# A change to a kernel

A Trainium2 kernel in raw Bass. Each change is traced through the code before it is run; then its result is given, and at the end why.

## The inputs

From the reference program:

~~~python
D_MODEL = 1024
BATCH = 1
SEQ = 2048
DEPTH = 1
CHUNK = 64
Q_BLOCK = 128
EPS = 1e-6
NEG_INF = -1e30
ATT_HEADS = 8
ATT_KV_HEADS = 2
ATT_HEAD_DIM = 64
ATT_Q_WIDTH = ATT_HEADS * ATT_HEAD_DIM
ATT_KV_WIDTH = ATT_KV_HEADS * ATT_HEAD_DIM
IDX_HEADS = 8
IDX_DIM = 32
TOPK_MAX = 256
ROPE_THETA = 500000.0
ROPE_FRACTION = 4
MLSTM_HEADS = 4
MLSTM_HEAD_DIM = 128
MLSTM_WIDTH = MLSTM_HEADS * MLSTM_HEAD_DIM
CONV_WIDTH = 4
N_GROUPS = 4
EXPERTS_PER_GROUP = 8
N_EXPERTS = N_GROUPS * EXPERTS_PER_GROUP
TOP_K_EXPERTS = 2
D_EXPERT = 512
MOE_BLOCK = 128
SPLIT_SIZES = (ATT_Q_WIDTH, ATT_KV_WIDTH, ATT_KV_WIDTH,
               IDX_HEADS * IDX_DIM, IDX_DIM, IDX_HEADS,
               MLSTM_WIDTH, MLSTM_WIDTH, MLSTM_WIDTH, MLSTM_WIDTH,
               MLSTM_HEADS, MLSTM_HEADS,
               D_MODEL, D_MODEL)
D_IN_PROJ = sum(SPLIT_SIZES)
kernel_name = 'hybrid_dsa_mlstm_hmoe_block'
~~~

The reference program's inputs, by name, type and shape:

~~~text
x: float32 [1, 2048, 1024]
positions: int32 [1, 2048]
g_norm_mix: float32 [1, 1024]
w_in: float32 [1, 1024, 5168]
g_q_att: float32 [1, 64]
g_k_att: float32 [1, 64]
w_conv_mlstm: float32 [1, 4, 1024]
b_conv_mlstm: float32 [1, 1024]
b_igate: float32 [1, 4]
b_fgate: float32 [1, 4]
g_norm_mlstm_out: float32 [1, 512]
w_proj_att: float32 [1, 512, 1024]
w_proj_mlstm: float32 [1, 512, 1024]
w_out: float32 [1, 1024, 1024]
g_norm_moe: float32 [1, 1024]
w_router_group: float32 [1, 1024, 4]
b_router_group: float32 [1, 4]
w_router_expert: float32 [1, 1024, 32]
b_router_expert: float32 [1, 32]
w_exp_gate: float32 [1, 32, 1024, 512]
w_exp_up: float32 [1, 32, 1024, 512]
w_exp_down: float32 [1, 32, 512, 1024]
~~~

## The kernel

This version passes the check below. Parts that the changes do not touch are left out, as marked.

~~~python
import math
from contextlib import ExitStack
import concourse.bass as bass
from concourse import mybir
import numpy as np
F32 = mybir.dt.float32
F32R = mybir.dt.float32r
BF16 = mybir.dt.bfloat16
I32 = mybir.dt.int32
U32 = mybir.dt.uint32
ALU = mybir.AluOpType
ACT = mybir.ActivationFunctionType
AX = mybir.AxisListType
P = 128
SEQ, DM = 2048, 1024
NT = SEQ // P
KT = DM // P
NCH = SEQ // 512
# ... lines 19 to 21 left out
AH, AKV, AD = 8, 2, 64
# ... lines 23 to 28 left out
W_A = AH * AD + 2 * AKV * AD + IH * ID + ID + IH
# ... lines 30 to 41 left out
class Steps:
    def __init__(self, eng, sem):
        self.eng, self.sem, self.done, self.at, self.k = eng, sem, 0, 0, 0
    def __call__(self, ins):
        ins.then_inc(self.sem, 1)
        self.k += 1
        self.eng.wait_ge(self.sem, self.at + (self.done + self.k))
    def body(self, at):
        self.at, self.k = at, 0
    def end(self, trips, per):
        assert self.k == per, (self.k, per)
        self.done, self.at, self.k = self.done + trips * per, 0, 0
class Prog:
# ... lines 55 to 65 left out
    def semaphores(self, c, prefix="", from_start=""):
# ... lines 67 to 70 left out
        def sem(name):
            held.append(nc.alloc_semaphore(prefix + name))
            if name in first:
                nc.gpsimd.sem_inc(held[-1], START)
            return held[-1]
# ... lines 76 to 90 left out
def merge_and_output(pg, LG, BI):
# ... lines 92 to 98 left out
    with ExitStack() as c:
        sb = lambda n, s, d=F32: c.enter_context(nc.sbuf_tensor("o_" + n, s, d))
        sem = pg.semaphores(c, "o_")
# ... lines 102 to 125 left out
        (consts, setup, sum_in, rec_ok, rec_st, rec_in, n_ok, yh, yl, ph, pl, wh, wl) = (sem(n) for n in (
            "consts", "setup", "sum_in", "rec_ok", "rec_st", "rec_in", "normed", "y_hi_ok", "y_lo_ok", "p_hi_ok", "p_lo_ok", "w_hi_ok", "w_lo_ok"))
# ... lines 128 to 132 left out
        def _(sp):
# ... lines 134 to 155 left out
            def inverses(g):
# ... lines 157 to 160 left out
                for z in range(2):
                    sp.dma_start(REC[z * AD:(z + 1) * AD, :, :], rec_d[z::2, g * W:(g + 1) * W].partition_broadcast(AD)).then_inc(rec_in, 16)
# ... lines 163 to 221 left out
        def _(act):
            def proj_weights(u):
# ... lines 224 to 227 left out
                nc.scalar.copy(p_hi[:, b, :, :], PR[:, b, :, :]).then_inc(ph, 1)
            def rows(g, at):
                for x in at:
# ... lines 231 to 237 left out
                    nc.scalar.copy(y_hi[:, k, :], REC[:, k, :] if k < 4 else YR[:, k - 4, :]).then_inc(yh, 1)
            def merged(u):
# ... lines 240 to 243 left out
                nc.scalar.copy(m_hi[:, m, :], MR[:, u % 2, :]).then_inc(mh, 1)
            def transposed(t):
                for z in range(2):
# ... lines 247 to 249 left out
                    nc.scalar.copy(XT[:, 4 * z:4 * z + 4, :], pt[:, :, :]).then_inc(xt_ok, 1)
# ... lines 251 to 263 left out
            for g in range(NGRP):
                for m in range(KT):
# ... lines 266 to 272 left out
                    if g == 0:
                        act.wait_ge(w_in[m % 2], 16 * (m // 2 + 1))
                        nc.scalar.copy(w_hi[:, m, :], X[:, m % 2, :]).then_inc(wh, 1)
# ... lines 276 to 285 left out
        def _(dve):
            v = nc.vector
            def proj_weights(u):
# ... lines 289 to 292 left out
                v.tensor_tensor(p_lo[:, b, :, :], PR[:, b, :, :], p_hi[:, b, :, :].bitcast(F32), ALU.subtract).then_inc(pl, 1)
# ... lines 294 to 298 left out
            def rows(g, at):
                for x in at:
# ... lines 301 to 305 left out
                    v.tensor_tensor(y_lo[:, k, :], raw, y_hi[:, k, :].bitcast(F32), ALU.subtract).then_inc(yl, 1)
# ... lines 307 to 318 left out
            def merged(u):
# ... lines 320 to 323 left out
                v.tensor_tensor(m_lo[:, m, :], MR[:, u % 2, :], m_hi[:, m, :].bitcast(F32), ALU.subtract).then_inc(ml, 1)
# ... lines 325 to 346 left out
            for g in range(NGRP):
                for m in range(KT):
# ... lines 349 to 353 left out
                    if g == 0:
                        dve.wait_ge(wh, m + 1)
                        v.tensor_tensor(w_lo[:, m, :], X[:, m % 2, :], w_hi[:, m, :].bitcast(F32), ALU.subtract).then_inc(wl, 1)
# ... lines 357 to 430 left out
def route_and_experts(pg, LG, BI):
# ... lines 432 to 435 left out
    with ExitStack() as c:
        sb = lambda n, s, d=F32: c.enter_context(nc.sbuf_tensor("e_" + n, s, d))
        sem = pg.semaphores(c, "e_", "y_ps ya_ok yv_ok")
# ... lines 439 to 455 left out
        at = 0
        def carve(*shape):
            nonlocal at
            size = math.prod(shape)
            at += size
            axes = " ".join("abcd"[:len(shape)])
            return room[:, at - size:at].rearrange(f"p ({axes}) -> p {axes}", **dict(zip("abcd", shape)))
# ... lines 463 to 468 left out
        assert at <= XBUF * DM
# ... lines 470 to 479 left out
        (r_set, own, ex_in, ex_ok, cnt_in, cnt_ps, ef_in, ef_ps, be_ok, hot_ok, blk_ok, row_ok, tab_ps, tab_ok) = (sem("r_" + n) for n in (
            "set", "own", "ex_in", "ex_ok", "cnt_in", "cnt_ps", "ef_in", "ef_ps", "be_ok", "hot_ok", "blk_ok", "row_ok", "tab_ps", "tab_ok"))
# ... lines 482 to 498 left out
        def _(sp):
            def load_gate_up(e, cond, last=None):
                for u in range(KT):
                    if last is not None:
# ... lines 503 to 506 left out
            def load_down(e, cond, last=None):
                for k in range(KH):
                    if last is not None:
# ... lines 510 to 522 left out
            with sp.Fori(1, NBLK) as n:
                with sp.If(n < used):
                    before, this, after = expert(n - 1), expert(n), expert(n + 1)
                    load_gate_up(after, dict(cond=after != this), n)
                    load_down(this, dict(cond=this != before), n - 1)
# ... lines 528 to 603 left out
        def _(pe):
# ... lines 605 to 612 left out
            for s in range(2 * NT):
                if s % NT == 0:
                    pe.wait_ge(row_ok, s // NT + 1)
# ... lines 616 to 668 left out
        def _(act):
# ... lines 670 to 673 left out
            for u in range(EARLY):
                act.wait_ge(w_in[u], 32)
                nc.scalar.copy(w_hi[:, u, :], raw[:, u, :]).then_inc(gh, 1)
# ... lines 677 to 679 left out
            def rows(n):
                act.wait_ge(xt_ps, n + 1)
                act.wait_ge(gu_ps, n * KT)
                nc.scalar.copy(x_hi[:, :, :], psX[:, :, :]).then_inc(xh_ok, 1)
            def gate_up_weights(n, lo, hi, first=False):
                for u in range(lo, hi):
# ... lines 686 to 688 left out
                    nc.scalar.copy(w_hi[:, u, :], raw[:, u, :]).then_inc(gh, 1)
# ... lines 690 to 693 left out
            def down_operands(n):
                act.wait_ge(ht_ps, n + 1)
                act.wait_ge(y_ps, n + START)
                nc.scalar.copy(h_hi[:, :, :], psH[:, :, :]).then_inc(hh_ok, 1)
                for k in range(KH):
                    act.wait_ge(w_in[KT + k], 16 * n + 16)
                    nc.scalar.copy(w_hi[:, KT + k, :], raw[:, KT + k, :]).then_inc(dh, 1)
            def result(n):
                act.wait_ge(y_ps, n + 1 + START)
                act.wait_ge(y_st, 16 * n + PRIMED)
                nc.scalar.copy(Y[:, 0:512], psY[:, 0:512]).then_inc(ya_ok, 1)
            act.wait_ge(xt_ps, 1)
            nc.scalar.copy(x_hi[:, :, :], psX[:, :, :]).then_inc(xh_ok, 1)
# ... lines 707 to 732 left out
        def _(dve):
# ... lines 734 to 751 left out
            v.tensor_tensor(ge, groups, gm[:, :, :].broadcast_to([P, NT, NG]), ALU.subtract).then_inc(ex_in, 1)
# ... lines 753 to 758 left out
            v.tensor_tensor(df[:, :, :], m2[:, :, :], m1[:, :, :], ALU.subtract).then_inc(ex_in, 1)
# ... lines 760 to 779 left out
            s(v.tensor_scalar(nb[:, :], nb[:, :], MAGIC, None, ALU.subtract))
            s(v.tensor_scalar(nb[:, 0:1], nb[:, 0:1], 1.0, None, ALU.max))
            s(v.tensor_tensor_scan(be[:, :], nb[:, :], nb[:, :], 0.0, ALU.add, ALU.bypass))
            s(v.tensor_tensor(bs[:, 0, :], be[:, :], nb[:, :], ALU.subtract))
# ... lines 784 to 791 left out
            s(v.tensor_scalar(BLf[:, :, :], BLf[:, :, :], MAGIC, MAGIC, ALU.add, ALU.subtract))
            v.tensor_tensor(hot, BLf[:, :, :].broadcast_to([P, 2 * NT, NBLK]), cf[:, :, 0:NBLK].broadcast_to([P, 2 * NT, NBLK]), ALU.is_equal).then_inc(hot_ok, 1)
            s(v.scalar_tensor_tensor(out=ROWf[:, :, :], in0=BLf[:, :, :], scalar=-float(P), in1=SLf[:, :, :], op0=ALU.mult, op1=ALU.add))
            for k in range(2):
                part = slice(k * NT, (k + 1) * NT)
                v.tensor_tensor(in_row[:, part, :], ROWf[:, part, :].broadcast_to([P, NT, P]), cf[:, :, :].broadcast_to([P, NT, P]), ALU.is_equal
                                ).then_inc(row_ok, 1)
# ... lines 799 to 808 left out
            for u in range(EARLY):
                dve.wait_ge(gh, u + 1)
                v.tensor_tensor(w_lo[:, u, :], raw[:, u, :], w_hi[:, u, :].bitcast(F32), ALU.subtract).then_inc(gl, 1)
            used, end = blocks_in_use(dve)
            def rows(n):
                dve.wait_ge(xh_ok, n + 1)
                nc.vector.tensor_tensor(x_lo[:, :, :], psX[:, :, :], x_hi[:, :, :].bitcast(F32), ALU.subtract).then_inc(xl_ok, 1)
            def gate_up_weights(n, lo, hi):
                for u in range(lo, hi):
                    dve.wait_ge(gh, n * KT + (u + 1))
                    nc.vector.tensor_tensor(w_lo[:, u, :], raw[:, u, :], w_hi[:, u, :].bitcast(F32), ALU.subtract).then_inc(gl, 1)
# ... lines 820 to 823 left out
            def down_operands(n):
                dve.wait_ge(hh_ok, n + 1)
                nc.vector.tensor_tensor(h_lo[:, :, :], psH[:, :, :], h_hi[:, :, :].bitcast(F32), ALU.subtract).then_inc(hl_ok, 1)
                for k in range(KH):
                    dve.wait_ge(dh, n * KH + (k + 1))
                    nc.vector.tensor_tensor(w_lo[:, KT + k, :], raw[:, KT + k, :], w_hi[:, KT + k, :].bitcast(F32), ALU.subtract).then_inc(dl, 1)
# ... lines 830 to 883 left out
def project_head(pg, h_hi, h_lo, w_raw, w_hi, w_lo):
    nc, i = pg.nc, pg.i
    proj = pg.dram("projT", (CT * P, SEQ))
    qh_d, kh_d = pg.dram("q_parts", (2, AH * AD, SEQ)), pg.dram("k_parts", (2, AKV * AD, SEQ))
    iqh_d, ikh_d = pg.dram("iq_parts", (2, IH * ID, SEQ)), pg.dram("ik_parts", (2, ID, SEQ))
    v_d = pg.dram("v", (P, NT, AKV, AD))
    iw_d = pg.dram("iw", (P, NT, IH))
    with ExitStack() as c:
        sem = pg.semaphores(c)
        w_v = i["w_in"].rearrange("(k p) n -> p k n", p=P)
        head_operands(pg, c, sem, h_hi, h_lo, w_v, w_raw, w_hi, w_lo)
def head_operands(pg, c, sem, h_hi, h_lo, w_v, w_raw, w_hi, w_lo):
    nc, i = pg.nc, pg.i
    sb = lambda n, s, d=F32: c.enter_context(nc.sbuf_tensor("a_" + n, s, d))
# ... lines 898 to 900 left out
    turn_a, turn_i, same = sb("turn_heads", [P, P]), sb("turn_index", [P, P]), sb("same_head", [P, P])
# ... lines 902 to 936 left out
    def _(sp):
# ... lines 938 to 941 left out
        def store(u):
            tile, q = ORDER[u // NCH], u % NCH
            if u >= ROPED:
                sp.wait_ge(aux_ok, u + 9)
                sp.dma_start(pg.d["v"][:, 4 * q:4 * q + 4, :, :], T1[:, u % 2, :].rearrange("p (t v d) -> p t v d", v=AKV, d=AD)).then_inc(v_st[u % 2], 16)
# ... lines 947 to 973 left out
        for b in range(2):
            sp.dma_start(gains[b * AD:(b + 1) * AD, 0:1], i["g_q_att"].rearrange("(d o) -> d o", o=1)).then_inc(loads, 16)
            sp.dma_start(gains[b * AD:(b + 1) * AD, 1:2], i["g_k_att"].rearrange("(d o) -> d o", o=1)).then_inc(loads, 16)
# ... lines 977 to 998 left out
    def _(pool):
# ... lines 1000 to 1005 left out
        for tile, d, half in ((turn_i, ID, 4), (turn_a, AD, 8)):
# ... lines 1007 to 1013 left out
        own(nc.gpsimd.memset(same[0:AD, 0:AD], 1.0))
        nc.gpsimd.memset(same[AD:P, AD:P], 1.0).then_inc(setup, 1)
# ... lines 1016 to 1086 left out
    def _(act):
        def weights(m):
# ... lines 1089 to 1091 left out
            nc.scalar.copy(w_hi[:, m % 2, :, :], w_raw[:, :, :]).then_inc(wh_ok, 1)
        def take(u):
# ... lines 1094 to 1109 left out
            else:
                nc.scalar.copy(X[:, u % 3, :], ps[:, u % 4, :]).then_inc(x_ok, 1)
                act.wait_ge(x_ok, u + 1)
                act.sem_inc(ev_ok, 1)
        def tables(first):
            for a in range(first, first + 8):
                act.wait_ge(aux_ps, a + 1)
                nc.scalar.copy(TAB[:, a // 4, cols(a % 4)], aux[:, a % 2, :]).then_inc(aux_ok, 1)
        def other(u):
            act.wait_ge(aux_ps, u + 9)
            q = u % NCH
            if u < KEY:
                nc.scalar.copy(IWs[:, 4 * q:4 * q + 4, :], aux[:, u % 2, :].rearrange("p (t n) -> p t n", n=P)[:, :, ID:ID + IH]).then_inc(aux_ok, 1)
            elif u < ROPED:
                nc.scalar.activation(SQ[:, u % 3, :], aux[:, u % 2, :], ACT.Sqrt, bias=eps[:, :], scale=1.0 / AD).then_inc(aux_ok, 1)
            else:
# ... lines 1126 to 1128 left out
                nc.scalar.copy(T1[:, u % 2, :], aux[:, u % 2, :]).then_inc(aux_ok, 1)
        def high(u):
# ... lines 1131 to 1133 left out
            nc.scalar.copy(HI[:, u % 2, :], T1[:, u % 2, :]).then_inc(hi_ok, 1)
# ... lines 1135 to 1142 left out
        def turned(t):
            for h, ks in halves(t):
                act.wait_ge(tr_done, h + 1)
                nc.scalar.copy(h_hi[:, ks, t * P:(t + 1) * P], aux[:, h % 2, :].rearrange("p (k n) -> p k n", n=P)).then_inc(hi_done, 1)
# ... lines 1147 to 1178 left out
    def _(dve):
        v = nc.vector
        own = Steps(dve, own_v)
        def weights(m):
            dve.wait_ge(wh_ok, m + 1)
            v.tensor_tensor(w_lo[:, m % 2, :, :], w_raw[:, :, :], w_hi[:, m % 2, :, :].bitcast(F32), ALU.subtract).then_inc(wl_ok, 1)
        def expand(a):
            table, q = a // 4, a % 4
            src, d, half, step = ((cos, ID, 4, 2), (sin, ID, 4, 2), (cos, AD, 8, 1), (sin, AD, 8, 1))[table]
# ... lines 1188 to 1212 left out
        def low(u):
# ... lines 1214 to 1216 left out
            v.tensor_tensor(LO[:, u % 2, :], T1[:, u % 2, :], HI[:, u % 2, :].bitcast(F32), ALU.subtract).then_inc(lo_ok, 1)
# ... lines 1218 to 1226 left out
        def turned(t):
            for h, ks in halves(t):
                dve.wait_ge(hi_done, h + 1)
                at = slice(t * P, (t + 1) * P)
                v.tensor_tensor(h_lo[:, ks, at], aux[:, h % 2, :].rearrange("p (k n) -> p k n", n=P), h_hi[:, ks, at].bitcast(F32), ALU.subtract).then_inc(lo_done, 1)
# ... lines 1232 to 1245 left out
        v.tensor_scalar(gains[:, 0:1], gains[:, 0:1], AD ** -0.5, None, ALU.mult)
# ... lines 1247 to 1253 left out
        own(v.tensor_scalar(K, K, MAGIC, None, ALU.subtract))
        own(v.tensor_scalar(KH, K, 1 / 2048, MAGIC, ALU.mult, ALU.add))
        own(v.tensor_scalar(KH, KH, MAGIC, 2048.0, ALU.subtract, ALU.mult))
        own(v.tensor_tensor(KL, K, KH, ALU.subtract))
# ... lines 1258 to 1309 left out
def tail_and_index(pg, h_hi, h_lo, w_raw, w_hi, w_lo):
# ... lines 1311 to 1314 left out
    with ExitStack() as c:
        sb = lambda n, s, d=F32: c.enter_context(nc.sbuf_tensor("x_" + n, s, d))
        sem = pg.semaphores(c, "x_")
        out_t = sb("out", [P, 2, 512])
        IK, IQ, IW = sb("ik", [P, SEQ], F32R), sb("iq", [P, 2, IH, P], F32R), sb("iw", [P, NT, IH])
        S, R, G = sb("score", [P, 4, SEQ]), sb("relu", [P, 2, 1024]), sb("above", [P, SEQ], BF16)
# ... lines 1321 to 1344 left out
        def _(sp):
            def load(m):
                at, w = cols(m)
                if m > READY:
                    sp.wait_ge(wl_ok, m - READY)
                sp.dma_start(w_raw[:, :, 0:w], w_v[:, :, at:at + w]).then_inc(w_in, 16)
            def store(u):
                at, w = cols(u // NCH)
                sp.wait_ge(ev_ok, u + 1)
                sp.dma_start(proj[at:at + w, (u % NCH) * 512:(u % NCH + 1) * 512], out_t[0:w, u % 2, :]).then_inc(stored[u % 2], 16)
# ... lines 1355 to 1373 left out
        def _(pool):
# ... lines 1375 to 1389 left out
            for z in (cnt, need, thr):
                nc.gpsimd.memset(z[:, :], 1.0 if z is thr else 0.0)
# ... lines 1392 to 1406 left out
        def _(pe):
# ... lines 1408 to 1427 left out
            def z(k):
                n, h, lo, hi = SCORE_STEPS[k]
                x = BLOCKS.index(n)
# ... lines 1431 to 1464 left out
        def _(act):
            pace, state = Pace(), [0, 0]
            def weights(m):
# ... lines 1468 to 1470 left out
                nc.scalar.copy(w_hi[:, m % 2, :, 0:w], w_raw[:, :, 0:w]).then_inc(wh_ok, 1)
            def out(u):
                w = cols(u // NCH)[1]
                act.wait_ge(unit_ok, u + 1)
                if u >= 2:
                    act.wait_ge(stored[u % 2], 16 * (u // 2))
                nc.scalar.copy(out_t[0:w, u % 2, :], ps[0:w, u % 4, :]).then_inc(ev_ok, 1)
# ... lines 1478 to 1530 left out
        def _(dve):
# ... lines 1532 to 1534 left out
            def weights(m):
                w = cols(m)[1]
                dve.wait_ge(wh_ok, m - READY + 1)
                v.tensor_tensor(w_lo[:, m % 2, :, 0:w], w_raw[:, :, 0:w], w_hi[:, m % 2, :, 0:w].bitcast(F32), ALU.subtract).then_inc(wl_ok, 1)
# ... lines 1539 to 1549 left out
            for g, quad in enumerate(QUADS):
                for j, n in quad:
# ... lines 1552 to 1568 left out
                    own(v.memset(S[0:AD, j, W - AD:W], NEG))
# ... lines 1570 to 1640 left out
def attend_and_recur(pg):
# ... lines 1642 to 1647 left out
    m_d, wi_d, dec_d = pg.dram("m_neg_rows", (RW, P)), pg.dram("inter_rows", (RW, P)), pg.dram("decay_rows", (1, RW))
    end_d, car_d = pg.dram("chunk_ends", (RW, 2)), pg.dram("chunk_carry", (RW, 2))
    R4, E1, HALO = AH // AKV, MD + 1, CONV - 1
    KS_SCALE = MD ** -0.5
    AHEAD, RING = 4, 6
    STEPS = [(n, v) for n in range(NT) for v in range(AKV)]
    FIRST = [sum(n + 1 for n, _ in STEPS[:s]) for s in range(len(STEPS) + 1)]
    FLAT = FIRST[-1]
    at_nm, at_st, at = {0: 0}, {}, 1
    for s, (n, v) in enumerate(STEPS):
        for j in range(n + 1):
            at_st[s, j], at = at, at + 1
            if j == 0 and s + 1 < len(STEPS):
                at_nm[s + 1], at = at, at + 1
    def parts(n):
        return [(a, min(width(n), a + 512)) for a in range(0, width(n), 512)]
    LOG = [R4 * len(parts(n)) for n, _ in STEPS]
    def due(s, j):
        return LOG[s + AHEAD] * (j + 1) // (STEPS[s][0] + 1) if s + AHEAD < len(STEPS) else 0
    CHUNK0, PERIOD, NKC = 32, 15, 4
    UNITS_AT = [1 + 5 * m // 2 if q == 0 else CHUNK0 + 4 * PERIOD * (q - 1) - 11 + 7 * m for q in range(4) for m in range(2 * MH)]
    def chunk_at(f, off):
        c, r = divmod(f - CHUNK0 - off, PERIOD)
# ... lines 1671 to 1676 stand in the diff
        return FIRST.index(f - off) - 1 if f - off in FIRST[1:] else None
    with ExitStack() as c:
        sb = lambda n, s, d=F32: c.enter_context(nc.sbuf_tensor("t_" + n, s, d))
        sem = pg.semaphores(c, "t_")
        idb, mxp = sb("ident_b", [P, P], BF16), sb("max_part", [P, 2, R4, 4])
        KS, K2 = sb("k", [P, AKV, SEQ], F32R), sb("k_shift", [P, AKV, SEQ], F32R)
        Q, Q2 = sb("q", [P, 4, AH, P], F32R), sb("q_shift", [P, 4, AH, P], F32R)
        MB = sb("mask", [P, 4, SEQ], BF16)
# ... lines 1685 to 1691 stand in the diff
        nmx = sb("neg_max", [P, RING, R4])
        PT = sb("probT", [P, 3, 512])
        L = c.enter_context(nc.psum_tensor("t_L", [P, 3, 512], F32))
        ST = c.enter_context(nc.psum_tensor("t_ST", [P, 2, 512], F32))
        O = c.enter_context(nc.psum_tensor("t_O", [P, R4, P], F32))
        B2 = c.enter_context(nc.psum_tensor("t_B2", [P, 2, 512], F32))
        sum_in, rec_ok, rec_st = sem("sum_in"), sem("rec_ok"), sem("rec_st")
        gF, gI, ge, gl, gb, gd, gc, gM = (sb("g_" + n, [RW, P]) for n in ("F", "I", "e", "l", "b", "d", "cm", "M"))
        gW = sb("g_W", [RW, 4, P])
        bi, bf, one = (sb("g_" + n, [RW, 1]) for n in ("bi", "bf", "one"))
        ends, car, gx, gdec = sb("g_ends", [RW, 2]), sb("g_car", [RW, 2]), sb("g_x", [RW, 1]), sb("g_dec", [RW, 1])
        E4, C4, C2 = sb("g_E4", [MH, NT, 2]), sb("g_C4", [MH, NT + 1]), sb("g_C2", [MH, NT, 2])
        COL = sb("g_cols", [P, 4, MH, NT])
        U, TH = sb("v_U", [P, 3, HALO + 512]), sb("v_T", [P, 2, 512])
        wt, bt = sb("v_w", [P, CONV, 2 * MH]), sb("v_b", [P, 2 * MH])
        CAUS = sb("m_caus", [P, P])
        QW, AR, MP, KW, T1, T2, SQ = (sb("m_" + n, [P, MH, P]) for n in ("QW", "AR", "PT", "KW", "T1", "T2", "SQ"))
        VO, CN, N1 = (sb("m_" + n, [P, MH, E1]) for n in ("VO", "CN", "N1"))
        den, rec, ss, ms, rs, nw, sc = (sb("m_" + n, [P, MH]) for n in ("den", "rec", "ss", "ms", "rs", "nw", "sc"))
        magic = sb("m_magic", [P, MH], I32)
        SUM = sb("sums", [P, NGRP - 1, 32])
        hv = lambda z: z.rearrange("p (a b) n -> p a b n", b=2)
        wide = B2[:, :, :].rearrange("p a (b n) -> p a b n", b=2)[:, :, :, 0:E1]
        setup, idf_ok, idb_ok, row_ok = (sem(n) for n in ("setup", "idf_ok", "idb_ok", "row_ok"))
        k_in = [sem(f"k_in{q}") for q in range(NKC)]
        v_in = [sem(f"v_in{q}") for q in range(NKC)]
# ... lines 1718 to 1725 stand in the diff
        c_st = [sem(f"u_stored{b}") for b in range(3)]
        pad, y0_ok, tap_ok, th_ok, cy_ok = (sem("u_" + n) for n in ("pad", "y0_ok", "tap_ok", "th_ok", "out_ok"))
        x_in = [sem(f"m_x_in{b}") for b in range(2)]
        ym_st = [sem(f"m_stored{b}") for b in range(2)]
        (m_in, m_set, qw_ok, ar_ok, e_ok, s_ps, mp_ok, kw_ok, v_ps, vo_ok, n_ps, n1_ok, sq_ok, cs_ok, u_ps, cn_ok, t1_ok, h_ok, yt_ps, ym_ok) = (
            sem("m_" + n) for n in ("in", "set", "qw_ok", "ar_ok", "e_ok", "s_ps", "pt_ok", "kw_ok", "v_ps", "v_ok", "n_ps", "n1_ok", "sq_ok",
                                    "scaled_ok", "u_ps", "cn_ok", "t1_ok", "h_ok", "y_ps", "ym_ok"))
        block = c.enter_context(nc.Block())
        def queries(n):
            return pg.d["q_parts"].rearrange("s (h d) n -> s d h n", d=AD)[:, :, :, n * P:(n + 1) * P]
        def mask_loads(n):
            return 16 * (n // 4 if n % 4 < 2 else n // 4 + 1)
        def units_before(b, j):
            return len([k for k in range(j) if k % 3 == b])
        @block.sync
        def _(sp):
            def load(n):
                src = queries(n)
                for k in range(2):
                    sp.dma_start(Q[k * AD:(k + 1) * AD, n % 4, :, :].bitcast(F32), src[0]).then_inc(q_in[n % 4], 16)
                sp.dma_start(Q2[0:AD, n % 4, :, :].bitcast(F32), src[1]).then_inc(q_in[n % 4], 16)
                if n >= 2:
                    sp.dma_start(MB[:, n % 4, 0:width(n)], pg.d["mask"][n][:, 0:width(n)]).then_inc(mk_in[n % 4], 16)
# ... lines 1749 to 1751 left out
                    sp.wait_ge(tap_ok, j - 2)
                lo = max(0, q * 512 - HALO)
                sp.dma_start(U[:, b, HALO - (q * 512 - lo):HALO + 512], pg.d["projT"][C_MQK + m * P:C_MQK + (m + 1) * P, lo:(q + 1) * 512]
                             ).then_inc(u_in[b], 16)
            def store_unit(j):
                m, q, b = j % (2 * MH), j // (2 * MH), j % 3
                sp.wait_ge(cy_ok, j + 1)
                sp.dma_start(qk_d[m][:, q * 512:(q + 1) * 512], CY[:, b, :]).then_inc(c_st[b], 16)
            def load_chunk(k):
                b, at = k % 2, slice(k * P, (k + 1) * P)
                if k >= 2:
                    sp.wait_ge(ym_ok, k - 1)
                for s in range(3):
                    sp.wait_ge(c_st[s], 16 * units_before(s, 2 * MH * (k // 4 + 1)))
                for z in range(2):
                    sp.dma_start(X[:, b, z, :, :], qk_d[z * MH:(z + 1) * MH, :, at].rearrange("h p n -> p h n")).then_inc(x_in[b], 16)
                for z, row in ((2, C_MV), (3, C_MO)):
                    sp.dma_start(X[:, b, z, :, :], pg.d["projT"][row:row + MH * MD, at].rearrange("(h p) n -> p h n", p=P)).then_inc(x_in[b], 16)
                for to, rows in ((MN, m_d), (WI, wi_d)):
                    sp.dma_start(to[:, b, :, :], rows.rearrange("(h c) n -> c h n", c=NT)[k].partition_broadcast(P)).then_inc(x_in[b], 16)
            def load_keys(q):
                part = slice(q * 512, (q + 1) * 512)
                keys = pg.d["k_parts"].rearrange("s (v d) n -> s d v n", d=AD)[:, :, :, part]
# ... lines 1775 to 1782 stand in the diff
                load_unit(j)
            load(3)
            load_keys(1)
            sp.dma_start(GN[:, :, :].rearrange("p h n -> p (h n)"), i["g_norm_mlstm_out"].partition_broadcast(P)).then_inc(m_in, 16)
# ... lines 1787 to 1792 stand in the diff
                if f == 6:
                    sp.wait_ge(g_dma, 16)
                    sp.dma_start(E4[:, :, :], end_d.rearrange("(h c) k -> h c k", c=NT)).then_inc(g_dma, 16)
                if f == 9:
                    sp.wait_ge(g_w, 2)
                    sp.dma_start(car_d.rearrange("(h c) k -> h c k", c=NT), C2[:, :, :]).then_inc(g_dma, 16)
                if f == 11:
                    sp.wait_ge(g_dma, 48)
                    sp.dma_start(car[:, :], car_d).then_inc(g_dma, 16)
                if f == 17:
                    sp.wait_ge(g_w, 3)
                    sp.wait_ge(g_ex, 6)
                    sp.dma_start(m_d, gM[:, :]).then_inc(g_dma, 16)
                    sp.dma_start(wi_d, gW[:, 1, :]).then_inc(g_dma, 16)
                    sp.dma_start(dec_d.rearrange("o r -> r o"), gdec[:, :]).then_inc(g_dma, 16)
                if f == 20:
                    sp.wait_ge(g_dma, 112)
                    sp.dma_start(DEC[:, :, :].rearrange("p h c -> p (h c)"), dec_d[0].partition_broadcast(P)).then_inc(m_in, 16)
                j = unit_at(f, 4)
                if j is not None:
                    store_unit(j)
                    if j + 3 < len(UNITS_AT):
                        load_unit(j + 3)
# ... lines 1816 to 1822 left out
                if k is not None:
                    sp.wait_ge(ym_ok, k + 1)
                    sp.dma_start(ym_d[:, :, k * P:(k + 1) * P], YM[:, k % 2, :, :]).then_inc(ym_st[k % 2], 16)
            def store(s):
                n, v = STEPS[s]
                sp.wait_ge(ou_ok, s + 1)
                for k in range(2):
                    sp.dma_start(y_d[k * AD:(k + 1) * AD, 2 * v:2 * v + 2, n * P:(n + 1) * P],
                                 OU[0:AD, s % 3, k::2, :]).then_inc(y_st[s % 3], 16)
                sp.dma_start(sum_d[v * R4:(v + 1) * R4, n * P:(n + 1) * P].rearrange("(o h) n -> o h n", o=1), OU[AD:AD + 1, s % 3, :, :]
                             ).then_inc(y_st[s % 3], 16)
            for f in range(FLAT + 20):
                s = ended(f, 1)
                if s is not None:
# ... lines 1837 to 1853 left out
        @block.gpsimd
        def _(pool):
            g = nc.gpsimd
            own = Steps(pool, setup)
            rows = lambda at: pg.d["projT"][at:at + MH, :].rearrange("h (c n) -> (h c) n", n=P)
            pool.dma_start(gI[:, :], rows(C_IF)).then_inc(g_in, 16)
            pool.dma_start(gF[:, :], rows(C_IF + MH)).then_inc(g_in, 16)
            pool.dma_start(bi[:, :], i["b_igate"]).then_inc(g_in, 16)
            pool.dma_start(bf[:, :], i["b_fgate"]).then_inc(g_in, 16)
            pool.dma_start(wt[:, :, :], i["w_conv_mlstm"]).then_inc(c_in, 16)
            pool.dma_start(bt[:, :], i["b_conv_mlstm"]).then_inc(c_in, 16)
            identity(nc, pool, idb[:, :], idb_ok)
            identity(nc, pool, idf[:, :], idf_ok)
            pool.wait_ge(idb_ok, 2)
            pool.wait_ge(idf_ok, 2)
            g.memset(one[:, :], 1.0)
            g.memset(C4[:, 0:1], 0.0)
            own(g.memset(U[:, :, 0:HALO], 0.0))
            pool.sem_inc(pad, 1)
            for n in range(2):
                own(g.memset(MB[:, n, 0:width(n)], 0.0))
                own(g.memset(MB[0:AD, n, width(n) - AD:width(n)], NEG))
            pool.sem_inc(mk_set, 1)
# ... lines 1877 to 1883 stand in the diff
                    pool.wait_ge(st_ok, at_nm[s - RING] + 1)
# ... lines 1885 to 1891 stand in the diff
                    if k:
                        pool.wait_ge(n_ps, k)
                    g.tensor_tensor(QW[:, :, :], X[:, k % 2, 0], WI[:, k % 2], ALU.mult).then_inc(qw_ok, 1)
                k = chunk_at(f, 7)
                if k is not None:
                    pool.wait_ge(n_ps, k + 1)
                    if k:
                        pool.wait_ge(cn_ok, k)
                    else:
                        pool.wait_ge(m_in, 32)
                    g.tensor_tensor(CN[:, :, :], CN[:, :, :], DEC[:, :, k:k + 1].broadcast_to([P, MH, E1]), ALU.mult).then_inc(cs_ok, 1)
                k = chunk_at(f, 11)
                if k is not None:
                    pool.wait_ge(t1_ok, k + 1)
                    if k:
                        pool.wait_ge(yt_ps, k)
                    g.tensor_tensor(T2[:, :, :], T1[:, :, :], GN[:, :, :], ALU.mult).then_inc(h_ok, 1)
# ... lines 1909 to 1914 stand in the diff
            own(g.memset(CAUS[:, :], 0.0))
            own(g.affine_select(out=CAUS[:, :], in_=CAUS[:, :], compare_op=ALU.is_ge, fill=NEG, base=0,
                                pattern=[[1, P]], channel_multiplier=-1))
            g.memset(magic[:, :], 0x5F3759DF)
            g.memset(VO[:, :, MD:E1], 1.0)
            g.memset(CN[:, :, :], 0.0).then_inc(m_set, 1)
# ... lines 1921 to 1926 stand in the diff
            for f in range(FLAT, FLAT + 20):
                side(f)
        @block.tensor
        def _(pe):
            made = 0
            def logits(s, x):
                n, v = STEPS[s]
                h, (lo, hi) = v * R4 + x // len(parts(n)), parts(n)[x % len(parts(n))]
                if x == 0 and v == 0:
                    pe.wait_ge(q_in[n % 4], 48 * (n // 4 + 1))
                if n == lo // P and v == 0:
                    pe.wait_ge(k_in[lo // 512], 48)
                if made >= 3:
                    pe.wait_ge(mx_ok, made - 2)
                nc.tensor.matmul(L[:, made % 3, 0:hi - lo], Q[:, n % 4, h, :], KS[:, v, lo:hi], start=True, stop=True).then_inc(l_ok, 1)
            def shift_row(s):
                u = at_nm[s]
                pe.wait_ge(d_ok, s + 1)
                if u >= 2:
                    pe.wait_ge(p_ok, u - 1)
                nc.tensor.matmul(ST[:, u % 2, :], ROW[:, :], D[:, s % RING, :, :].rearrange("p h n -> p (h n)"),
                                 start=True, stop=True).then_inc(st_ok, 1)
            def logits_t(s, j):
                n, v = STEPS[s]
                u = at_st[s, j]
                if j == 0:
                    pe.wait_ge(p_ok, at_nm[s] + 1)
                    if v == 0:
                        if n >= 2:
                            pe.wait_ge(mk_in[n % 4], mask_loads(n))
# ... lines 1957 to 1966 stand in the diff
                nc.tensor.matmul(o, MB[:, n % 4, keys], idb[:, :].unsqueeze(1).broadcast_to([P, R4, P]), start=False, stop=False)
# ... lines 1968 to 1977 stand in the diff
                    pe.wait_ge(g_ex, 6)
                    for z in range(4):
                        last = nc.tensor.transpose(B2[:, 0, z * RW:(z + 1) * RW], gW[:, z, :], idf[0:RW, 0:RW])
                    last.then_inc(g_tr, 1)
                k = chunk_at(f, 15)
                if k is not None:
                    pe.wait_ge(h_ok, k + 1)
                    pe.wait_ge(cn_ok, k + 1)
                    for h in range(MH):
                        last = nc.tensor.transpose(B2[:, 1, h * P:(h + 1) * P], T2[:, h, :], idf[:, :])
                    last.then_inc(yt_ps, 1)
                k = chunk_at(f, 0)
                if k is not None:
                    pe.wait_ge(x_in[k % 2], 96 * (k // 2 + 1))
                    if k:
                        pe.wait_ge(cn_ok, k)
                    else:
                        pe.wait_ge(g_ev, 1)
                    for h in range(MH):
                        last = nc.tensor.matmul(B2[:, 0, h * P:(h + 1) * P], X[:, k % 2, 1, h, :], X[:, k % 2, 0, h, :], start=True, stop=True)
                    last.then_inc(s_ps, 1)
                k = chunk_at(f, 2)
                if k is not None:
# ... lines 2001 to 2006 left out
                if k is not None:
                    pe.wait_ge(mp_ok, k + 1)
                    for h in range(MH):
                        last = nc.tensor.transpose(B2[:, 0, h * P:(h + 1) * P], X[:, k % 2, 2, h, :], idf[:, :])
                    last.then_inc(v_ps, 1)
                k = chunk_at(f, 6)
                if k is not None:
                    pe.wait_ge(kw_ok, k + 1)
                    pe.wait_ge(vo_ok, k + 1)
                    pe.wait_ge(qw_ok, k + 1)
                    pe.wait_ge(m_set, 1)
                    for h in range(MH):
                        o = wide[:, h // 2, h % 2, :]
                        nc.tensor.matmul(o, QW[:, h, :], CN[:, h, :], start=True, stop=False)
                        last = nc.tensor.matmul(o, MP[:, h, :], VO[:, h, :], start=False, stop=True)
                    last.then_inc(n_ps, 1)
                k = chunk_at(f, 9)
                if k is not None:
                    pe.wait_ge(n1_ok, k + 1)
                    for h in range(MH):
                        last = nc.tensor.matmul(wide[:, h // 2, h % 2, :], KW[:, h, :], VO[:, h, :], start=True, stop=True)
                    last.then_inc(u_ps, 1)
            for s in range(AHEAD):
                for x in range(LOG[s]):
                    logits(s, x)
                    made += 1
# ... lines 2033 to 2053 stand in the diff
        def _(act):
            a = nc.scalar
            def shift_row(s):
                n, v = STEPS[s]
                act.wait_ge(st_ok, at_nm[s] + 1)
                a.copy(Q2[AD:P, n % 4, v * R4:(v + 1) * R4, :],
                       ST[AD:P, at_nm[s] % 2, :].rearrange("p (h n) -> p h n", n=P)).then_inc(p_ok, 1)
            def side(f):
                if f == 1:
                    act.wait_ge(setup, 1)
                    act.wait_ge(own_s, 2)
                    a.activation(ge[:, :], gl[:, :], ACT.Exp, scale=-1.0).then_inc(g_ex, 1)
                    act.wait_ge(g_ex, 1)
                    a.activation(gl[:, :], ge[:, :], ACT.Ln, bias=one[:, :]).then_inc(g_ex, 1)
                if f == 15:
                    act.wait_ge(g_w, 3)
                    for z in range(1, 4):
                        a.activation(gW[:, z, :], gW[:, z, :], ACT.Exp).then_inc(g_ex, 1)
                    a.activation(gdec[:, :], gdec[:, :], ACT.Exp).then_inc(g_ex, 1)
                j = unit_at(f, 0)
                if j is not None:
                    m, b = j % (2 * MH), j % 3
                    if j == 0:
# ... lines 2077 to 2083 left out
                if j is not None:
# ... lines 2085 to 2087 left out
                    a.activation(TH[:, j % 2, :], CY[:, j % 3, :], ACT.Tanh).then_inc(th_ok, 1)
                k = chunk_at(f, -3)
                if k is not None:
                    act.wait_ge(ar_ok, k + 1)
                    a.activation(AR[:, :, :], AR[:, :, :], ACT.Exp).then_inc(e_ok, 1)
                    act.wait_ge(x_in[k % 2], 96 * (k // 2 + 1))
                    a.activation(X[:, k % 2, 3], X[:, k % 2, 3], ACT.Tanh, scale=0.5).then_inc(e_ok, 1)
                k = chunk_at(f, 4)
                if k is not None:
                    act.wait_ge(v_ps, k + 1)
                    act.wait_ge(m_set, 1)
                    if k:
                        act.wait_ge(u_ps, k)
                    a.copy(VO[:, :, 0:MD], B2[:, 0, :].rearrange("p (h n) -> p h n", n=P)).then_inc(vo_ok, 1)
                k = chunk_at(f, 7)
                if k is not None:
                    act.wait_ge(n_ps, k + 1)
                    if k:
                        act.wait_ge(t1_ok, k)
                    a.copy(hv(N1[:, :, :]), wide).then_inc(n1_ok, 1)
                    act.wait_ge(n1_ok, k + 1)
                    a.activation(den[:, :], N1[:, :, MD], ACT.Abs).then_inc(sq_ok, 1)
                    a.activation(SQ[:, :, :], N1[:, :, 0:MD], ACT.Square).then_inc(sq_ok, 1)
# ... lines 2111 to 2133 stand in the diff
                side(f)
        @block.vector
        def _(dve):
            v_ = nc.vector
            own = Steps(dve, own_s)
            seen = 0
            def maximum(s, x, seen):
                n, v = STEPS[s]
                if v == 0 and x == 0:
                    if n >= 2:
                        dve.wait_ge(mk_in[n % 4], mask_loads(n))
                    else:
                        dve.wait_ge(mk_set, 1)
                h, p = divmod(x, len(parts(n)))
                lo, hi = parts(n)[p]
                dve.wait_ge(l_ok, seen + 1)
                if seen >= 3:
                    dve.wait_ge(mx_ok, seen - 2)
                v_.tensor_tensor_reduce(junk[:, seen % 3, 0:hi - lo], L[:, seen % 3, 0:hi - lo], MB[:, n % 4, lo:hi], 1.0, -3e38,
                                        ALU.add, ALU.max, mxp[:, s % 2, h, p:p + 1]).then_inc(mx_ok, 1)
            def negated(s, seen):
                dve.wait_ge(mx_ok, seen)
                v_.tensor_reduce(nmx[:, s % RING, :], mxp[:, s % 2, :, 0:len(parts(STEPS[s][0]))], AX.X, ALU.max, negate=True).then_inc(nm_ok, 1)
            def side(f):
# ... lines 2158 to 2166 left out
                if f == 2:
                    dve.wait_ge(g_ex, 2)
                    own(v_.tensor_tensor(gF[:, :], gF[:, :], gl[:, :], ALU.subtract))
                    own(v_.tensor_tensor_scan(gb[:, :], gF[:, :], gF[:, :], 0.0, ALU.add, ALU.bypass))
                    own(v_.tensor_tensor(gd[:, :], gI[:, :], gb[:, :], ALU.subtract))
# ... lines 2172 to 2179 left out
                if f == 14:
                    dve.wait_ge(g_dma, 64)
                    own(v_.tensor_scalar(gM[:, :], gc[:, :], car[:, 0:1], None, ALU.max))
                    own(v_.tensor_tensor(gx[:, :], ends[:, 0:1], car[:, 1:2], ALU.subtract))
# ... lines 2184 to 2196 left out
                if j is not None:
# ... lines 2198 to 2206 left out
                if j is not None:
# ... lines 2208 to 2211 left out
                if k is not None:
# ... lines 2213 to 2221 left out
                if k is not None:
# ... lines 2223 to 2229 left out
                if k is not None:
# ... lines 2231 to 2237 left out
                if k is not None:
# ... lines 2239 to 2244 left out
                if k is not None:
# ... lines 2246 to 2253 left out
                    own(v_.tensor_tensor(rs[:, :].bitcast(I32), magic[:, :], rs[:, :].bitcast(I32), ALU.subtract))
                k = chunk_at(f, 9)
                if k is not None:
# ... lines 2257 to 2265 left out
                if k is not None:
# ... lines 2267 to 2274 left out
            for s, (n, v) in enumerate(STEPS):
                x = 0
                for j in range(n + 1):
# ... lines 2278 to 2285 left out
                    side(FIRST[s] + j)
            for f in range(FLAT, FLAT + 20):
                side(f)
def build(nc, ins, out):
    pg = Prog(nc, ins)
    pg.out = out
# ... lines 2292 to 2300 left out
    with ExitStack() as c:
        LG, BI = c.enter_context(nc.sbuf_tensor("logits", [P, NT, NG + NE], F32)), c.enter_context(nc.sbuf_tensor("router_bias", [P, 1, NG + NE], F32))
        c.enter_context(nc.sbuf_tensor("to_512_bytes", [P, 120], F32))
# ... lines 2304 to 2317 left out
~~~

## The check

Each version is built for the chip and then run in the instruction-level simulator with its race detector on. The run must end, and the outputs must be finite and agree with the reference within bounds. A version can fail by a data race, a semaphore race, a deadlock, NaN or inf, wrong values, a read of memory that it has not written, or a refusal by the build. The simulator fills memory that was never written with NaN and refuses most reads of bytes that still belong to an earlier tile.

## Change 1, to the kernel above

~~~diff
--- before.py
+++ after.py
@@ -1671,6 +1671,8 @@
         return c if r == 0 and 0 <= c < NT else None
     def unit_at(f, off):
         return UNITS_AT.index(f - off) if f - off in UNITS_AT else None
+    V_AT = (3, 28, 60)
+    SPLIT_AT = (8, 40, 80)
     def sums(d, g):
         return d[:, g * 512:(g + 1) * 512].rearrange("h (a b) -> h a b", b=32)
     def ended(f, off):
@@ -1685,7 +1687,9 @@
         X, MN, WI = sb("m_X", [P, 2, 4, MH, P]), sb("m_MN", [P, 2, MH, P]), sb("m_WI", [P, 2, MH, P])
         CY, YM, GN = sb("v_Y", [P, 3, 512]), sb("m_Y", [P, 2, MH, P]), sb("m_gain", [P, MH, MD])
         OU, DEC = sb("out", [AD + 1, 3, R4, P]), sb("m_DEC", [P, MH, NT])
-        V = sb("v", [P, NT, AKV, AD + 1])
+        VR = sb("v", [P, 4, AKV, AD])
+        VH, VL = sb("v_hi", [P, NT, AKV, AD + 1], F32R), sb("v_lo", [P, NT, AKV, AD], F32R)
+        PH, PL = sb("probT_hi", [P, 3, 512], F32R), sb("probT_lo", [P, 3, 512], F32R)
         D, ROW = sb("diag_max", [P, RING, R4, P], F32R), sb("to_row", [P, P], F32R)
         idf = sb("ident", [P, P])
         junk = sb("junk", [P, 3, 512], BF16)
@@ -1718,8 +1722,8 @@
         q_in = [sem(f"q_in{b}") for b in range(4)]
         mk_in = [sem(f"mask_in{b}") for b in range(4)]
         y_st = [sem(f"y_stored{b}") for b in range(3)]
-        mk_set, l_ok, mx_ok, nm_ok, d_ok, st_ok, p_ok, pv_ok, ou_ok = (sem(n) for n in (
-            "mask_set", "l_ok", "mx_ok", "nm_ok", "d_ok", "st_ok", "p_ok", "pv_ok", "out_ok"))
+        mk_set, l_ok, mx_ok, nm_ok, d_ok, st_ok, p_ok, ph_ok, pl_ok, pv_ok, ou_ok, vh_ok, vl_ok = (sem(n) for n in (
+            "mask_set", "l_ok", "mx_ok", "nm_ok", "d_ok", "st_ok", "p_ok", "p_hi_ok", "p_lo_ok", "pv_ok", "out_ok", "v_hi_ok", "v_lo_ok"))
         g_w, g_ex, g_tr, g_ev, g_dma, own_s = (sem("g_" + n) for n in ("w", "ex", "tr", "ev", "dma", "own"))
         g_in, c_in, taps = pg.sw_sem("t_g_in"), pg.sw_sem("t_u_in"), sem("u_taps_ok")
         u_in = [sem(f"u_in{b}") for b in range(3)]
@@ -1775,8 +1779,12 @@
                 for k in range(2):
                     sp.dma_start(KS[k * AD:(k + 1) * AD, :, part].bitcast(F32), keys[k]).then_inc(k_in[q], 16)
                 sp.dma_start(K2[0:AD, :, part].bitcast(F32), keys[0]).then_inc(k_in[q], 16)
-                sp.dma_start(V[:, 4 * q:4 * q + 4, :, 0:AD], pg.d["v"][:, 4 * q:4 * q + 4]).then_inc(v_in[q], 16)
+            def load_values(q):
+                if q:
+                    sp.wait_ge(vl_ok, q)
+                sp.dma_start(VR[:, :, :, :], pg.d["v"][:, 4 * q:4 * q + 4]).then_inc(v_in[q], 16)
             load_keys(0)
+            load_values(0)
             load(1)
             load(2)
             for j in range(3):
@@ -1787,6 +1795,8 @@
             def side(f):
                 if f in (28, 60):
                     load_keys(2 + f // 60)
+                if f in V_AT:
+                    load_values(V_AT.index(f) + 1)
                 if f == 4:
                     sp.wait_ge(g_w, 1)
                     sp.dma_start(end_d, ends[:, :]).then_inc(g_dma, 16)
@@ -1877,7 +1887,7 @@
             own(g.memset(ROW[:, :].bitcast(F32), 0.0))
             own(g.memset(ROW[:, AD:AD + 1].bitcast(F32), 1.0))
             own(g.memset(K2[AD:AD + 1, :, 0:512].bitcast(F32), 1.0))
-            g.memset(V[:, :, :, AD:AD + 1], 1.0).then_inc(row_ok, 1)
+            g.memset(VH[:, :, :, AD:AD + 1].bitcast(F32), 1.0).then_inc(row_ok, 1)
             def diagonal(s):
                 pool.wait_ge(nm_ok, s + 1)
                 if s >= RING:
@@ -1885,7 +1895,17 @@
                 for h in range(R4):
                     last = g.tensor_scalar(D[:, s % RING, h, :], idf[:, :], nmx[:, s % RING, h:h + 1], None, ALU.mult)
                 last.then_inc(d_ok, 1)
+            def values_low(q):
+                pool.wait_ge(vh_ok, q + 1)
+                g.tensor_tensor(VL[:, 4 * q:4 * q + 4, :, :], VR[:, :, :, :], VH[:, 4 * q:4 * q + 4, :, 0:AD].bitcast(F32), ALU.subtract).then_inc(vl_ok, 1)
+            def probabilities_low(f):
+                pool.wait_ge(ph_ok, f + 1)
+                if f >= 3:
+                    pool.wait_ge(pv_ok, f - 2)
+                g.tensor_tensor(PL[:, f % 3, :], PT[:, f % 3, :], PH[:, f % 3, :].bitcast(F32), ALU.subtract).then_inc(pl_ok, 1)
             def side(f):
+                if f in SPLIT_AT:
+                    values_low(SPLIT_AT.index(f) + 1)
                 k = chunk_at(f, -4)
                 if k is not None:
                     pool.wait_ge(x_in[k % 2], 96 * (k // 2 + 1))
@@ -1909,6 +1929,8 @@
             pool.wait_ge(row_ok, 1)
             for s in range(AHEAD):
                 diagonal(s)
+            values_low(0)
+            pool.wait_ge(vl_ok, 1)
             pool.wait_ge(d_ok, AHEAD)
             g.memset(K2[AD:AD + 1, :, 512:SEQ].bitcast(F32), 1.0).then_inc(row_ok, 1)
             pool.wait_ge(row_ok, 2)
@@ -1921,6 +1943,7 @@
             pool.wait_ge(m_set, 1)
             for s, (n, v) in enumerate(STEPS):
                 for j in range(n + 1):
+                    probabilities_low(FIRST[s] + j)
                     side(FIRST[s] + j)
                 if s + AHEAD < len(STEPS):
                     diagonal(s + AHEAD)
@@ -1957,10 +1980,8 @@
                         else:
                             pe.wait_ge(mk_set, 1)
                 pe.wait_ge(p_ok, u - 1)
-                if n == j and j % 4 == 0 and v == 0:
-                    pe.wait_ge(v_in[j // 4], 16)
-                    if j == 4:
-                        pe.wait_ge(row_ok, 2)
+                if n == j == 4 and v == 0:
+                    pe.wait_ge(row_ok, 2)
                 o = ST[:, u % 2, :]
                 keys = slice(j * P, (j + 1) * P)
                 nc.tensor.matmul(o, KS[:, v, keys], Q[:, n % 4, v * R4:(v + 1) * R4, :], start=True, stop=False)
@@ -1968,10 +1989,16 @@
                 nc.tensor.matmul(o, K2[0:AD + 1, v, keys], Q2[0:AD + 1, n % 4, v * R4:(v + 1) * R4, :], start=False, stop=True).then_inc(st_ok, 1)
             def values(s, j):
                 n, v = STEPS[s]
-                pe.wait_ge(p_ok, at_st[s, j] + 1)
+                f = FIRST[s] + j
+                if n == j and j % 4 == 0 and v == 0:
+                    pe.wait_ge(vl_ok, j // 4 + 1)
+                pe.wait_ge(ph_ok, f + 1)
                 if j == 0 and s:
                     pe.wait_ge(ou_ok, s)
-                nc.tensor.matmul(O[0:AD + 1, :, :], V[:, j, v, :], PT[:, (FIRST[s] + j) % 3, :], start=(j == 0), stop=(j == n)).then_inc(pv_ok, 1)
+                nc.tensor.matmul(O[0:AD + 1, :, :], VH[:, j, v, :], PH[:, f % 3, :], start=(j == 0), stop=False)
+                nc.tensor.matmul(O[0:AD, :, :], VL[:, j, v, :], PH[:, f % 3, :], start=False, stop=False)
+                pe.wait_ge(pl_ok, f + 1)
+                nc.tensor.matmul(O[0:AD + 1, :, :], VH[:, j, v, :], PL[:, f % 3, :], start=False, stop=(j == n)).then_inc(pv_ok, 1)
             def side(f):
                 if f == 17:
                     pe.wait_ge(g_w, 3)
@@ -2033,21 +2060,22 @@
             pe.wait_ge(row_ok, 1)
             pe.wait_ge(idb_ok, 2)
             shift_row(0)
-            before = None
+            before = []
             for s, (n, v) in enumerate(STEPS):
                 x = 0
                 for j in range(n + 1):
                     logits_t(s, j)
                     if j == 0 and s + 1 < len(STEPS):
                         shift_row(s + 1)
-                    if before:
-                        values(*before)
-                    before = (s, j)
+                    if len(before) == 2:
+                        values(*before.pop(0))
+                    before.append((s, j))
                     while x < due(s, j):
                         logits(s + AHEAD, x)
                         made, x = made + 1, x + 1
                     side(FIRST[s] + j)
-            values(*before)
+            for at in before:
+                values(*at)
             for f in range(FLAT, FLAT + 20):
                 side(f)
         @block.scalar
@@ -2111,23 +2139,36 @@
             for k in range(2):
                 act.dma_start(Q[k * AD:(k + 1) * AD, 0, :, :].bitcast(F32), queries(0)[0]).then_inc(q_in[0], 16)
             act.dma_start(Q2[0:AD, 0, :, :].bitcast(F32), queries(0)[1]).then_inc(q_in[0], 16)
+            def values_high(q):
+                act.wait_ge(v_in[q], 16)
+                a.copy(VH[:, 4 * q:4 * q + 4, :, 0:AD], VR[:, :, :, :]).then_inc(vh_ok, 1)
+            def probabilities_high(s, j):
+                f = FIRST[s] + j
+                act.wait_ge(p_ok, at_st[s, j] + 1)
+                if f >= 3:
+                    act.wait_ge(pv_ok, f - 2)
+                a.copy(PH[:, f % 3, :], PT[:, f % 3, :]).then_inc(ph_ok, 1)
             def out(s):
                 act.wait_ge(pv_ok, FIRST[s + 1])
                 if s >= 3:
                     act.wait_ge(y_st[s % 3], 48 * (s // 3))
                 a.copy(OU[:, s % 3, :, :], O[0:AD + 1, :, :]).then_inc(ou_ok, 1)
             shift_row(0)
+            values_high(0)
             for s, (n, v) in enumerate(STEPS):
                 for j in range(n + 1):
                     u, f = at_st[s, j], FIRST[s] + j
                     act.wait_ge(st_ok, u + 1)
                     if f >= 3:
-                        act.wait_ge(pv_ok, f - 2)
+                        act.wait_ge(pl_ok, f - 2)
                     a.activation(PT[:, f % 3, :], ST[:, u % 2, :], ACT.Exp).then_inc(p_ok, 1)
                     if j == 0 and s + 1 < len(STEPS):
                         shift_row(s + 1)
-                    if j == 0 and s:
-                        out(s - 1)
+                    probabilities_high(s, j)
+                    if ended(f, 1) is not None:
+                        out(ended(f, 1))
+                    if f in SPLIT_AT:
+                        values_high(SPLIT_AT.index(f) + 1)
                     side(f)
             out(len(STEPS) - 1)
             for f in range(FLAT, FLAT + 20):
~~~

### Trace

1. Hunks in order.
 - `V_AT = (3, 28, 60)` and `SPLIT_AT = (8, 40, 80)` are added.
 - `V` becomes `VR` (4 tiles, F32) plus `VH`, `VL`, `PH`, `PL` in F32R.
 - Four semaphores are added: `ph_ok`, `pl_ok`, `vh_ok`, `vl_ok`.
 - Sync: the value load leaves `load_keys` for `load_values(q)`, called for q=0 in the prologue and then at `V_AT`.
 - Pool: the ones memset goes to `VH`; `values_low` and `probabilities_low` are new.
 - Tensor: the `v_in` wait goes; `values` becomes three matmuls into `O` and runs two trips late.
 - Scalar: `values_high` and `probabilities_high` are new, the exp waits on `pl_ok`, and `out` moves to `ended(f, 1)`.

2. Space, bytes per partition.
 - idb+mxp 384, KS+K2 32768, Q+Q2 32768, MB 16384, X 16384, MN+WI 8192, CY/YM/GN 12288, OU+DEC 6400.
 - New: VR 2048, VH 8320, VL 8192, PH+PL 12288.
 - D+ROW 12800, idf 512, junk 3072, nmx 96, PT 6144, g-rows 4096, gW 2048, small gate tensors 360, COL 1024, U 6180, TH 4096, wt+bt 160, CAUS 512, seven m-tiles 14336, VO/CN/N1 6192, small 128, SUM 384.
 - Total 218556, against 196028 before. The Trainium skill's SBUF page gives 229376 active and about 212992 after the descriptor scratch, so this looks 5564 over.

3. Is 212992 the limit that this build applies? The passing `tail_and_index` answers.
 - `h_hi` and `h_lo` cover 8 x 2048 fp32 (65536 each, 131072), and the weight operands need 4096 + 8192 + 8192.
 - Its own tensors: out 4096, IK 8192, IQ 8192, IW 512, S 32768, R 8192, G 4096.
 - That is 217600 before the left-out tensors, and it builds. The limit here is thus above 212992, and step 2's overflow is not established. The new total, 218556, is under 229376. The scratch setting is not printed, so some risk remains.

4. PSUM and operands. L 3, ST 2, O 1 and B2 2 banks make 8, unchanged. `VR`, `PT` and `PH` are SBUF, so Pool may read them. Pool already writes F32R in `D`. The new matmul pairs are F32R on both sides. The stationary `VH[:, j, v, :]` has 65 columns; the Trainium skill does not say whether float32r restricts that count.

5. Accumulation in `O`. At j=0 the first matmul has start=True on rows 0:65 and clears three quadrants. The `VL` product touches rows 0:64 with bits already set, and adds. The `VH`·`PL` product adds on 0:65. At j>0 no start is given. Row 64 receives ones·(PH+PL), so the denominator is whole. Only lo·lo is missing, a second-order term.

6. Value staging, q=0. Sync loads `VR`; Scalar waits `v_in[0]` 16, copies, vh_ok=1; Pool waits it, subtracts, vl_ok=1; Tensor waits `vl_ok` 1 at f=0. Can the prologue lock? Pool has issued all four diagonals before `values_low(0)`. Scalar's preceding `shift_row(0)` needs st_ok 1, which needs d_ok 1 and row_ok 1, both from earlier Pool work. It proceeds.

7. q=1: Sync f=3 waits vl_ok 1, which covers Pool's read of `VR` and, through `vh_ok`, Scalar's. Split at f=8 gives vl_ok=2. First use: FIRST[8]=20, j=4, f=24. q=2: load at 28 waits vl_ok 2, split at 40, use at 72+8=80. q=3: load at 60 waits vl_ok 3 (from f=40), split at 80, use at 156+12=168. All are early enough. Ones in column 64: the memset precedes row_ok 1, which Tensor waits on; the copies write 0:AD only.

8. Probability rings of three.
 - Exp f waits `pl_ok` f-2, so low(f-3) has finished with `PT`; low(f-3) itself waited for the high copy. This replaces the old `pv_ok` wait, since Tensor no longer reads `PT`.
 - `PH` write f waits `pv_ok` f-2 (values f-3 complete, increment on the third matmul); Pool's read of `PH` f-3 is covered by the exp wait.
 - `PL` write f waits `pv_ok` f-2.
 - Scalar rereads its own `PT` only after `wait_ge(p_ok, at_st[s, j] + 1)`. At j=0 `shift_row` comes between and count u+2 may already stand; the threshold u+1 needs the exp done, in queue order.

9. The removed `p_ok` wait in `values`: `ph_ok` f+1 implies it. `ST` reuse stays guarded by `pe.wait_ge(p_ok, u - 1)`. The row_ok 2 wait remains at n=j=4, v=0.

10. `out` placement. FIRST = 0,1,2,4,6,9…, so out(0) at f=2, out(1) at f=3, out(2) at f=5. Does it lock against Tensor? out(0) needs values(0), which Tensor runs in trip 2 after `logits_t(2)` and `shift_row`; these need only older evacuations. values(1) in trip 3 waits ou_ok 1, given in Scalar trip 2. values(2) in trip 4 waits ou_ok 2, from trip 3. In general values(FIRST[s]) runs in trip FIRST[s]+2, one after its out. Last: out(30) at 257, out(31) after the loop; Tensor's tail runs values for f=270 and 271, reaching pv_ok 272.

11. Pool now sits in the critical ring. Tensor trip F needs low(F-2), behind Pool side(F-3). That side waits, for instance, on `n_ps` at offset 7, produced by Tensor at offset 6, and `t1_ok` from Vector. `diagonal(s + AHEAD)` needs logits of Tensor's last trip of step s, whose own values call needs only low of two trips before. Trip 0: diagonal(4) needs nm_ok 5, from Tensor trip 0, whose `before` is empty. The ring advances. Some Vector and Sync side lines are left out.

12. Sync store at `ended(f, 1)` waits ou_ok s+1, now from Scalar trip f rather than f-1, before Scalar's side(f). Scalar needs Tensor trip f up to values(f-2), which rests on sides up to f-1. Scalar's `y_st` wait concerns store(s-3), several trips older. No cycle shows.

13. Weighing: no race, uninitialised read or cycle is found in the printed lines. The riskiest new access is the exp overwriting `PT[:, f % 3, :]` while Pool may still read it; `act.wait_ge(pl_ok, f - 2)` closes it. Residual risks are the unseen space limit, the 65-column F32R stationary operand and the left-out side waits. The forecast is that the version passes.

Verdict before the run: it passes the check (chance of passing: 80 in 100).

### Result

The version passed the check. It also gave the right result on a Trainium2 chip.

## Why change 1 passed

A near version failed with a data race:

~~~text
RaceCondition: Serialization hazard (Pool instruction with Q7 core 4 writing SBUF partitions 64-79 then Pool instruction with Q7 core 0 writing SBUF partitions 64-79): the earlier instruction is Pool instruction #203 and engine Pool is only synchronized with Pool instructions through #202 when the current instruction issues; two Q7 cores both reading, or both writing, the same 16 SBUF partitions at the same time can corrupt data and hang the Pool engine (seen on trn2 hardware). Make the Pool engine wait for the earlier instruction's completion before it issues the current one.
Earlier instruction:
[cut]
~~~

From that version to this one:

~~~diff
--- before.py
+++ after.py
@@ -1931,4 +1931,5 @@
                 diagonal(s)
             values_low(0)
+            pool.wait_ge(vl_ok, 1)
             pool.wait_ge(d_ok, AHEAD)
             g.memset(K2[AD:AD + 1, :, 512:SEQ].bitcast(F32), 1.0).then_inc(row_ok, 1)
~~~

The easiest place to break is Pool's prologue. `values_low(0)` writes `VL` from partition 0 over all 128 partitions, so core 4 handles 64-79. The next Pool compute instruction, `g.memset(K2[AD:AD + 1, :, 512:SEQ].bitcast(F32), 1.0)`, starts at partition 64. Pool counts cores from the operand's start, so there core 0 writes.

`pool.wait_ge(d_ok, AHEAD)` covers only the four diagonals, issued before `values_low(0)`. In the kernel before the change they were the last Pool work ahead of this memset, so it sufficed. `pool.wait_ge(vl_ok, 1)` waits for the completion of the new subtraction and closes the gap.

The near version lacks only that line. Its message reports core 4 writing 64-79, then core 0 writing 64-79, with Pool synchronized through #202 and not #203. Likely #203 is the `VL` subtraction, #202 the last diagonal and the later instruction the `K2` memset; the cut message does not name them.

The rule comes from the message. The Trainium skill's GPSIMD page adds that consecutive Pool instructions are no barrier between cores. Different tensors do not help: the clash is over partitions. The existing `pool.wait_ge(row_ok, 2)` then orders the memset before later work. The `VL` and `PL` subtractions in the loop start at partition 0.

The trace in hindsight. The forecast was right. No step decided this risk: step 6 followed `vl_ok` to Tensor but never looked at Pool's own next instruction, the `K2` memset at partition 64, nor at the purpose of `pool.wait_ge(vl_ok, 1)`. Step 13 named the `PT` overwrite as riskiest instead. The recounts hold: 218556, 196028 and 217600 bytes, 8 banks, FIRST[8]=20, final count 272.

Steps 2 and 3 left the space limit open, and step 4 the 65-column F32R operand; the build and the correct chip result settle both for this kernel. Steps 11 and 12 rested partly on left-out side waits; the run that ended settles that no hang occurred.

To carry over. When a Pool instruction is inserted before one whose operand starts at another partition, map Q7 cores from each operand's own start, and check that a completion wait covers the inserted instruction, not just older ones, even if the tensors differ.
